# A change to a kernel

A Trainium2 kernel in Tile. Each change is traced through the code before it is run; then its result is given, and at the end why.

## The inputs

From the reference program:

~~~python
D_MODEL = 1024
BATCH = 1
SEQ = 256
DEPTH = 1
DEC_BATCH = 8
DEC_SEQ = 4
PAST_LEN = 256
PAGE_SIZE = 128
HEAD_DIM = 64
N_HEADS_SB = 8
N_HEADS_MOBA = 8
SB_WIDTH = N_HEADS_SB * HEAD_DIM
MOBA_WIDTH = N_HEADS_MOBA * HEAD_DIM
IN_WIDTH = 3 * SB_WIDTH + 3 * MOBA_WIDTH + 2 * D_MODEL
ROPE_DIM = HEAD_DIM // 4
ROPE_THETA = 500000.0
SB_Q_BLOCK = 128
MOBA_BLOCK = 256
MOBA_TOPK = 3
MOBA_Q_CHUNK = 16
N_GROUPS = 4
EXPERTS_PER_GROUP = 4
N_EXPERTS = N_GROUPS * EXPERTS_PER_GROUP
TOP_K_IN_GROUP = 2
D_EXPERT = 256
NORM_EPS = 1e-6
POOL_NUM = 5
POOL_DEN = 4
kernel_name = "stickbreak_moba_hiermoe_decode_step"
_drawn_inputs = setup_inputs
def setup_inputs(seed: int = 0) -> dict:
    key = jax.random.key(seed)
    ks = jax.random.split(key, 24)
    n_pages = PAST_LEN // PAGE_SIZE
    n_phys = (DEC_BATCH * n_pages * POOL_NUM) // POOL_DEN
    f32 = jnp.float32
    nrm = lambda k, shape, scale: jax.random.normal(k, shape, f32) * scale
    pool_shape = (DEPTH, n_phys, PAGE_SIZE, N_HEADS_SB, HEAD_DIM)
    pool_shape_m = (DEPTH, n_phys, PAGE_SIZE, N_HEADS_MOBA, HEAD_DIM)
    perm = jax.random.permutation(ks[6], n_phys)
    page_table = perm[:DEC_BATCH * n_pages].reshape(DEC_BATCH, n_pages).astype(jnp.int32)
    return {
        "x_prompt": nrm(ks[0], (BATCH, SEQ, D_MODEL), 1.0),
        "x_sample": nrm(ks[1], (DEC_BATCH, DEC_SEQ, D_MODEL), 1.0),
        "cache_sb_k": nrm(ks[2], pool_shape, 1.0),
        "cache_sb_v": nrm(ks[3], pool_shape, 1.0),
        "cache_moba_k": nrm(ks[4], pool_shape_m, 1.0),
        "cache_moba_v": nrm(ks[5], pool_shape_m, 1.0),
        "page_table": page_table,
        "g_mix": 1.0 + nrm(ks[7], (DEPTH, D_MODEL), 0.01),
        "w_in": nrm(ks[8], (DEPTH, D_MODEL, IN_WIDTH), D_MODEL ** -0.5),
        "w_proj_sb": nrm(ks[9], (DEPTH, SB_WIDTH, D_MODEL), SB_WIDTH ** -0.5),
        "w_proj_moba": nrm(ks[10], (DEPTH, MOBA_WIDTH, D_MODEL), MOBA_WIDTH ** -0.5),
        "w_out": nrm(ks[11], (DEPTH, D_MODEL, D_MODEL), D_MODEL ** -0.5),
        "g_ffn": 1.0 + nrm(ks[12], (DEPTH, D_MODEL), 0.01),
        "w_router_group": nrm(ks[13], (DEPTH, D_MODEL, N_GROUPS), D_MODEL ** -0.5),
        "b_router_group": nrm(ks[14], (DEPTH, N_GROUPS), 0.01),
        "w_router_expert": nrm(ks[15], (DEPTH, D_MODEL, N_EXPERTS), D_MODEL ** -0.5),
        "b_router_expert": nrm(ks[16], (DEPTH, N_EXPERTS), 0.01),
        "w_expert_gate": nrm(ks[17], (DEPTH, N_EXPERTS, D_MODEL, D_EXPERT), D_MODEL ** -0.5),
        "w_expert_up": nrm(ks[18], (DEPTH, N_EXPERTS, D_MODEL, D_EXPERT), D_MODEL ** -0.5),
        "w_expert_down": nrm(ks[19], (DEPTH, N_EXPERTS, D_EXPERT, D_MODEL), D_EXPERT ** -0.5),
        "g_final": 1.0 + nrm(ks[20], (D_MODEL,), 0.01),
    }
def setup_inputs(seed=0):
    import zlib
    import numpy as np
    out = dict(_drawn_inputs(seed))
    spreads = {}
    factors = {'b_router_expert': 6.313, 'g_final': 5.893}
    for name, (base, spread) in spreads.items():
        noise = np.random.default_rng([zlib.crc32(name.encode()), seed]).standard_normal(out[name].shape)
        drawn = base * np.exp(spread * noise) if base else spread * noise
        out[name] = __import__('jax').numpy.asarray(drawn.astype(out[name].dtype))
    for name, factor in factors.items():
        out[name] = (out[name] * factor).astype(out[name].dtype)
    return out
~~~

## The kernel

This version passes the check below. Parts that the changes do not touch are left out, as marked.

~~~python
from collections import deque
import numpy as np
import concourse.bass as bass
import concourse.tile as tile
from concourse import mybir
F32 = mybir.dt.float32
F32R = mybir.dt.float32r
BF16 = mybir.dt.bfloat16
I32 = mybir.dt.int32
AF = mybir.ActivationFunctionType
ALU = mybir.AluOpType
AX = mybir.AxisListType
PSUM = bass.MemoryType.PSUM
DRAM = bass.MemoryType.DRAM
D = 1024
NP_, NS = 256, 32
NT = NP_ + NS
NB, NQ = 8, 4
NH, HD = 8, 64
PAGE = 128
NPHYS = 20
NE, FE = 16, 256
CAP = 64
LATE = 5
NONE = 128 * LATE
EPS = 1e-6
NEG = -1e30
BIG = 32768
TW = (128, 128, 32)
def const_blob():
    p = np.arange(128)
    cols = {}
    cols["ident"] = np.eye(128)
    cols["strict"] = np.where(p[None, :] < p[:, None], 0.0, NEG)
    cols["incl"] = np.where(p[None, :] <= p[:, None], 0.0, NEG)
    b, q = p // 32, p % 4
    c = np.arange(4)
    cols["ns"] = np.where(c[None, :] < q[:, None], 0.0, NEG)
    cols["ni"] = np.where(c[None, :] <= q[:, None], 0.0, NEG)
    half = 8
    inv = np.float32(500000.0) ** (-np.arange(half, dtype=np.float32) / np.float32(half))
    for t in range(3):
        pos = (t * 128 + p if t < 2 else NP_ + p % 4).astype(np.float32)
        ang = (pos[:, None] * inv[None, :].astype(np.float32)).astype(np.float32)
        co, si = np.cos(ang), np.sin(ang)
        cols[f"rope{t}"] = np.concatenate([co, co, -si, si], axis=1)
    for g in range(2):
        cols[f"own{g}"] = (np.arange(8)[None, :] == (b + 4 * g)[:, None])
    cols["tri"] = (p[:, None] < p[None, :])
    cols["tok"] = np.concatenate([np.stack([p, np.full(128, 128 * t - BIG)], axis=1) for t in range(3)], axis=1)
    cols["pid2"] = p[:, None] % 64
    cols["io64"] = np.tile(1 + np.arange(64)[None, :], (128, 1))
    cols["g4"] = np.tile(np.arange(16)[None, :] // 4, (128, 1))
    cols["io16"] = np.tile(np.arange(16)[None, :], (128, 1))
    at, parts, off = {}, [], 0
    for k, v in cols.items():
        v = np.asarray(v, np.float32)
        at[k] = (off, off + v.shape[1])
        off += v.shape[1]
        parts.append(v)
    return np.ascontiguousarray(np.concatenate(parts, axis=1)), at
BLOB, AT = const_blob()
TC_ARGS = {"schedule_with_timeline_sim": True}
RINGS = (8, 5, 3, 3)
class Driver:
    def __init__(self):
        self.now = 0.0
        self.dense = deque()
        self.streams = []
    def spawn(self, gen, delay=0.0):
        self.streams.append([self.now + delay, gen])
    def add(self, gen):
        self.dense.append(gen)
    def step_dense(self):
        while self.dense:
            try:
                self.now += next(self.dense[0])
                return True
            except StopIteration:
                self.dense.popleft()
        return False
    def run(self, drain_dense=True):
        while True:
            for st in self.streams:
                if st[0] <= self.now:
                    try:
                        cost, lat = next(st[1])
                        self.now += cost
                        st[0] = self.now + lat
                    except StopIteration:
                        self.streams.remove(st)
                    break
            else:
                if not self.streams and not drain_dense:
                    return
                if self.step_dense():
                    continue
                if not self.streams:
                    return
                self.now = min(st[0] for st in self.streams)
def build(tc, I, O):
    nc = tc.nc
    V = nc.vector
    mm = nc.tensor.matmul
    cst = tc.alloc_tile_pool(name="cst", bufs=1)
    gt = tc.alloc_tile_pool(name="gt", bufs=2)
    wr = tc.alloc_tile_pool(name="wr", bufs=3)
    wp = tc.alloc_tile_pool(name="wp", bufs=3)
    gx = tc.alloc_tile_pool(name="gx", bufs=1)
    gy = tc.alloc_tile_pool(name="gy", bufs=1)
    at = tc.alloc_tile_pool(name="at", bufs=1)
    ps = tc.alloc_tile_pool(name="ps", bufs=4, space=PSUM)
    dr = tc.alloc_tile_pool(name="dr", bufs=1, space=DRAM)
    order = tc.manual_schedule(engines={mybir.EngineType.PE})
    order.__enter__()
    nc.scalar.preload_act_table_set("natural_log_exp_and_others")
    x2_d = dr.tile([NT, D + 4], F32, name="x2_d")
    y_d = dr.tile([NONE + 16, D], F32, name="y_d")
    NBUF = {"mm": 2, "at": 4, "ss": 1, "po": 1}
    def P(tag, name):
        return ps.tile([128, 512], F32, tag=tag, name=name, bufs=NBUF[tag])
    drv = Driver()
    xs = [at.tile([128, D], F32, tag="pg", name=f"xs{t}", bufs=5) for t in range(3)]
    blob = cst.tile([128, BLOB.shape[1]], F32, name="blob")
    gmix = cst.tile([128, 8], F32, name="gmix")
    ptb = cst.tile([128, 16], I32, name="ptb")
    nc.sync.dma_start(xs[0], I["x_prompt"][0:128, :])
    nc.scalar.dma_start(blob[:, 0:128], I["blob"][:, 0:128])
    nc.sync.dma_start(xs[1], I["x_prompt"][128:256, :])
    g8 = cst.tile([8, 128], F32, name="g8")
    nc.scalar.dma_start(g8, I["g_mix"].rearrange("(k p) -> k p", p=128))
    nc.sync.dma_start(xs[2][0:32], I["x_sample"])
    def cc(name):
        a, b = AT[name]
        return blob[:, a:b]
    ident = cc("ident")
    bfc = cst.tile([128, 128 * 3 + 4 * 2], BF16, name="bfc")
    identb = bfc[:, 0:128]
# ... lines 139 to 141 left out
    rst1 = cst.tile([128, 128 + NT], F32, name="rst1")
# ... lines 143 to 145 left out
    epst = cst.tile([128, 1], F32, name="epst")
    V.memset(epst, EPS)
    st = cst.tile([128, 3, 4], F32, name="st")
    def rstd_of(ss, out, n):
        nc.scalar.activation(out, ss, AF.Ln, bias=epst[:n], scale=1.0 / D)
        return nc.scalar.activation(out, out, AF.Exp, scale=-0.5)
    xTw = [gt.tile([128, 4 * NT], F32, tag="xT", name=f"xT{i}") for i in range(2)]
    xT = [t.rearrange("p (k t) -> p k t", k=4) for t in xTw]
    xTh = gy.tile([128, 8, NT], F32R, tag="th", name="xTh")
    xTl = gy.tile([128, 8, NT], F32R, tag="tl", name="xTl")
    rb = cst.tile([128, NT], F32, name="rb")
    rb8 = gx.tile([128, NT], F32, name="rb8")
    xsrc = [xs[0], xs[1], xs[2][0:32]]
    def warm(n, w):
        pt = P("mm", "warm")
        for _ in range(n):
            mm(pt[:, 0:w], ones[:, 0:128], rst1[:, 0:w], start=True, stop=True)
    raws, ring_after, later = {}, {}, {}
    def startup():
# ... lines 165 to 169 left out
        dg = [at.tile([128, 128], F32, tag="t2", name=f"dg{t}", bufs=5) for t in range(3)]
        junk = at.tile([128, D], F32, tag="pg", name="junk", bufs=5)
        pvs, xgs, xgt = [], [], []
        def place(i):
            kk, t = divmod(i, 3)
            return slice(4 * kk, 4 * kk + 4), slice(t * 128, t * 128 + TW[t]), TW[t]
        def square(t):
            n = TW[t]
            nc.scalar.activation(junk[:n], xsrc[t], AF.Square, accum_out=st[:n, t, 0:1])
            rstd_of(st[:n, t, 0:1], st[:n, t, 1:2], n)
        def diag(t):
            n = TW[t]
            V.tensor_scalar_mul(dg[t][:n, 0:n], ident[:n, 0:n], st[:n, t, 1:2])
        def keep_raw(i):
            ks, cols, n = place(i)
            V.tensor_copy(xT[i // 3][:, :, cols], pvs[i])
        def mul(i):
            ks, cols, n = place(i)
            if i < 3:
                xgt.append(at.tile([128, 1040], F32, tag="KT", name=f"xg{i}", bufs=4)[:, 0:1024].rearrange("p (k t) -> p k t", k=8))
            xgs.append(xgt[i % 3][:, ks, :])
            V.tensor_mul(xgs[i][:, :, 0:n], pvs[i], gmix[:, ks, None].broadcast_to([128, 4, n]))
        def high(i):
            ks, cols, n = place(i)
            nc.scalar.copy(xTh[:, ks, cols], xgs[i][:, :, 0:n])
        def low(i, eng):
            ks, cols, n = place(i)
            eng.tensor_sub(xTl[:, ks, cols], xgs[i][:, :, 0:n], xTh[:, ks, cols].bitcast(F32))
# ... lines 198 to 215 left out
        h = wp.tile([128, 8, 128], F32R, tag="wh", name="hi4")
# ... lines 217 to 223 left out
        l = wp.tile([128, 8, 128], F32R, tag="wl", name="li4")
# ... lines 225 to 239 left out
        pidx = cst.tile([128, NB], I32, name="pidx")
        for g in range(2):
            hs = slice(64 * g, 64 * g + 64)
            i = nc.gpsimd.tensor_scalar(pidx[hs], ptb[hs, g::2], float(PAGE // 2), cc("pid2")[hs], op0=ALU.mult, op1=ALU.add)
# ... lines 244 to 264 left out
    def raw(key, src, shape=(8, 256)):
        if key not in raws:
            t = wr.tile([128, *shape], F32, tag="raw", name=f"raw{key}")
# ... lines 268 to 277 left out
    def split_h(src, name, shape=(8, 128)):
        h = wp.tile([128, *shape], F32R, tag="wh", name=f"h{name}")
        nc.scalar.copy(h, src)
        return h
    def split_l(src, h, name, shape=(8, 128)):
        l = wp.tile([128, *shape], F32R, tag="wl", name=f"l{name}")
        V.tensor_sub(l, src, h.bitcast(F32))
        return l
    def split(src, name, shape=(8, 128)):
        if name in splits:
            return splits[name]
        h = split_h(src, name, shape)
        return h, split_l(src, h, name, shape)
    def held(h, l, mh, ml, o, ks=None):
        n = len(mh)
        ks = ks or range(n)
        for k in ks:
            mm(o, h[:, k, :], mh[k], start=(k == 0), stop=False)
            mm(o, h[:, k, :], ml[k], start=False, stop=False)
            yield 247.0
        for k in ks:
            mm(o, l[:, k, :], mh[k], start=False, stop=(k == n - 1))
            if k % 2:
                yield 247.0
    def ks_of(t, n):
        return [t[:, k, :] for k in range(n)]
    w_in = I["w_in"].rearrange("(k p) c -> p k c", p=128)
    def g1(ct, fin):
        c = ct // 2
        r = raw(f"i{c}", w_in[:, :, c * 256:(c + 1) * 256])
        with tc.issue_after(first[0].ins), tc.issue_after(first[1].ins):
            h, l = split(r[:, :, (ct % 2) * 128:(ct % 2) * 128 + 128], f"i{ct}")
        pt = P("mm", f"g{ct}")
        yield from held(h, l, ks_of(xTh, 8), ks_of(xTl, 8), pt[:, 0:NT])
        fin(pt[:, 0:NT])
    oT = [gy.tile([128, 4, NT], F32, name=f"oT{x}") for x in range(2)]
    gates = {}
    pad = []
    for i in range(3):
        t = at.tile([128, 384], F32, name=f"pad{i}")
# ... lines 318 to 320 left out
    S = [dict(), dict()]
    for x in range(2):
        S[x]["kT"] = at.tile([128, 4, NT], F32, tag="kT", name=f"kT{x}", bufs=2)
        S[x]["qT"] = at.tile([128, 4, NT], F32, tag="qT", name=f"qT{x}", bufs=2)
        S[x]["vn"] = at.tile([128, 3, 512], F32, tag="vn", name=f"vn{x}", bufs=2)
        S[x]["left"] = 12
    names = [("p_sbk", "p_sbv", "s_sbk", "s_sbv"), ("p_mk", "p_mv", "s_mk", "s_mv")]
    def store(dp, ds, j, nt):
        js = slice(j * 128, (j + 1) * 128)
        nc.sync.dma_start(O[dp].rearrange("(t p) c -> p t c", p=128)[:, :, js], nt[:, 0:2, :])
        nc.sync.dma_start(O[ds][:, js], nt[0:32, 2, :])
    def done(x):
        S[x]["left"] -= 1
        if S[x]["left"] == 0:
            drv.spawn(prompt_attn(x), (0.0, 500.0)[x])
            start_sample(x)
    def start_sample(x):
        if S[x]["left"] or (x == 1 and "through" not in S[0]):
            return
        Qb = at.tile([128, 4, NB, NH, NQ], F32, tag="Qb", name=f"Qb{x}")
        nc.gpsimd.memset(Qb, 0.0)
        for j in range(4):
            for s in range(2):
                nc.gpsimd.tensor_copy(Qb[64 * s:64 * s + 64, j, :, 2 * j + s, :],
                                      S[x]["qT"][64 * s:64 * s + 64, j, 256:NT].rearrange("p (b q) -> p b q", q=NQ))
        S[x]["Qb"] = Qb
        drv.spawn(sample_attn(x), (3904.0, 3300.0)[x])
    def to_nat(src, name):
        pt = P("at", f"nt{name}")
        pv = pt[:, 0:384].rearrange("p (t c) -> p t c", t=3)
        for t in range(3):
            nc.tensor.transpose(pv[:, t, :], src[:, t * 128:(t + 1) * 128], ident)
        return pv
    def k_plain(x, j):
        kT = S[x]["kT"]
        pt = P("at", f"ntk{x}{j}")
        pv = pt[:, 0:384].rearrange("p (t c) -> p t c", t=3)
        for t, a in enumerate((0, 128, NT - 128)):
            nc.tensor.transpose(pv[:, t, :], kT[:, j, a:a + 128], ident)
        nt = at.tile([128, 3, 128], F32, tag="nat", name=f"nk{x}{j}", bufs=4)
        nc.any.tensor_copy(nt[:, 0:2, :], pv[:, 0:2, :])
        nc.any.tensor_copy(nt[0:32, 2, :], pv[96:128, 2, :])
        store(names[x][0], names[x][2], j, nt)
        done(x)
        yield 270.0, 0.0
    def v_plain(x, j, src):
        pv = to_nat(src, f"v{x}{j}")
        vn = S[x]["vn"][:, :, j * 128:(j + 1) * 128]
        nc.any.tensor_copy(vn, pv)
        store(names[x][1], names[x][3], j, vn)
        done(x)
        yield 330.0, 0.0
# ... lines 373 to 375 left out
    def roped(x, j, src, isq):
        pv = to_nat(src, f"r{isq}{j}")
        nt = at.tile([128, 3, 128], F32, tag="nat", name=f"nr{isq}{j}", bufs=4)
        nc.any.tensor_copy(nt, pv)
        v = nt.rearrange("p t (h d) -> p t h d", d=HD)
        a = at.tile([128, 3, 2, 16], F32, tag="ra", name=f"ra{isq}{j}", bufs=2)
        b = at.tile([128, 3, 2, 16], F32, tag="rb", name=f"rb{isq}{j}", bufs=2)
        G = nc.vector
# ... lines 384 to 399 left out
    def next_pad():
        npad[0] += 1
        return pad[npad[0] % 3]
    def fin_k0(j):
        def fin(o):
            i = V.tensor_mul(S[0]["kT"][:, j, :], o, rb)
            if j == 0:
                first.append(i)
            with tc.issue_after(i.ins):
                for n in later[j]:
                    later["f"](n)
            drv.spawn(k_plain(0, j), 1620.0)
        return fin
    def fin_q0(j):
        def fin(o):
            V.tensor_mul(S[0]["qT"][:, j, :], o, rb8)
            done(0)
        return fin
    def fin_v(x, j):
        def fin(o):
            t = next_pad()
            V.tensor_mul(t[:, 0:NT], o, rb)
            drv.spawn(v_plain(x, j, t), 926.0)
        return fin
    def fin_r(x, j, isq):
        def fin(o):
            t = next_pad()
            V.tensor_mul(t[:, 0:NT], o, rb)
            drv.spawn(roped(x, j, t, isq), 712.0)
        return fin
    def fin_g(i):
        def fin(o):
            g = gx.tile([128, NT], F32, tag="g", name=f"gate{i}", bufs=18)
            V.tensor_mul(g, o, rb)
            gates[i] = g
        return fin
    def soft_sb(sc, w, resets, name):
        t = at.tile([128, 384], F32, tag="t1", name=f"t1{name}", bufs=2)
        nc.scalar.activation(t[:, :w], sc, AF.Abs)
        nc.scalar.activation(t[:, :w], t[:, :w], AF.Exp, scale=-1.0)
        nc.scalar.activation(t[:, :w], t[:, :w], AF.Ln, bias=1.0)
        s = at.tile([128, 384], F32, tag="t2", name=f"t2{name}", bufs=5)
        V.scalar_tensor_tensor(s[:, :w], sc, 0.0, t[:, :w], op0=ALU.max, op1=ALU.add)
        V.tensor_tensor_scan(out=t[:, :w][:, ::-1], data0=resets[:, ::-1], data1=s[:, :w][:, ::-1],
                             initial=0.0, op0=ALU.mult, op1=ALU.add)
        V.tensor_sub(s[:, :w], sc, t[:, :w])
        nc.scalar.activation(s[:, :w], s[:, :w], AF.Exp)
        return s
    last_exp = {}
    def soft_mx(sc, segs, name):
        s = at.tile([128, 384], F32, tag="t2", name=f"p{name}", bufs=5)
        m = at.tile([128, 4], F32, tag="m", name=f"m{name}", bufs=4)
        for i, (a, b) in enumerate(segs):
            V.tensor_reduce(m[:, i:i + 1], sc[:, a:b], axis=AX.X, op=ALU.max, negate=True)
            last_exp[name[0] == "s"] = nc.scalar.activation(s[:, a:b], sc[:, a:b], AF.Exp, bias=m[:, i:i + 1],
                                                            accum_out=m[:, 2 + i:3 + i])
        ns = len(segs)
        V.reciprocal(m[:, 2:2 + ns], m[:, 2:2 + ns])
        for i, (a, b) in enumerate(segs):
            V.tensor_scalar_mul(s[:, a:b], s[:, a:b], m[:, 2 + i:3 + i])
        return s
    def prompt_attn(x):
# ... lines 462 to 481 left out
        for i in range(5):
# ... lines 483 to 489 left out
            j = i - 1
            wait = max(0.0, t0[j] + lat - drv.now)
            if wait:
                yield 0.0, wait
# ... lines 494 to 510 left out
    def pages(src, b, name):
        t = at.tile([128, 1024], F32, tag="pg", name=name, bufs=5)
        nc.gpsimd.indirect_dma_start(out=t, out_offset=None, in_=src,
                                     in_offset=bass.IndirectOffsetOnAxis(ap=pidx[:, b:b + 1], axis=0),
                                     bounds_check=NPHYS * PAGE // 2 - 1, oob_is_err=False)
        return t.rearrange("p (c d) -> p c d", c=2)
    def sample_attn(x):
        ck, cv = (I["cache_sb_k"], I["cache_sb_v"]) if x == 0 else (I["cache_moba_k"], I["cache_moba_v"])
        kT, vn, Qb = S[x]["kT"], S[x]["vn"], S[x]["Qb"]
        for G in range(2):
            pt = P("ss", f"ss{x}{G}")
            KT = []
            for bb in range(4):
                b = 4 * G + bb
                kp = pages(ck, b, f"kp{x}{b}")
                kt = at.tile([128, 1040], F32, tag="KT", name=f"KT{x}{b}", bufs=4).rearrange("p (j t) -> p j t", j=4)
# ... lines 527 to 550 left out
            own = at.tile([128, 8, 4], F32, tag="own", name=f"own{x}{G}", bufs=2)
# ... lines 552 to 560 left out
            for c in range(2):
                for bb in range(4):
                    mm(po[32 * bb:32 * bb + 32, :], aT[:, c * 128 + 32 * bb:c * 128 + 32 * bb + 32], vps[bb][:, c, :],
                       start=False, stop=(c == 1))
            om = at.tile([128, 512], F32, tag="om", name=f"om{x}{G}")
            nc.any.tensor_copy(om, po)
            yield 2700.0, 3712.0
            pd = P("at", f"pd{x}{G}")
            for j in range(4):
                nc.tensor.transpose(pd[:, 120 * j:120 * j + 128], om[:, j * 128:(j + 1) * 128], ident)
            pv = pd.rearrange("p (j b h q) -> p j b h q", j=4, b=4, q=NQ)
            ov = oT[x][:, :, 256 + 16 * G:272 + 16 * G].rearrange("p j (b q) -> p j b q", q=NQ)
            for s in range(2):
                rs = slice(64 * s, 64 * s + 64)
                nc.any.tensor_copy(ov[rs], pv[rs, :, :, s, :])
            yield 430.0, 0.0
        if x == 0:
            S[0]["through"] = True
            start_sample(1)
    pidx = startup()
    for j in range(2, 4):
        drv.add(g1(4 + j, fin_k0(j)))
    for j in range(4):
        drv.add(g1(8 + j, fin_v(0, j)))
    for j in range(4):
        drv.add(g1(j, fin_q0(j)))
    for j in range(4):
        drv.add(g1(16 + j, fin_r(1, j, 0)))
    for j in range(4):
        drv.add(g1(12 + j, fin_r(1, j, 1)))
    for j in range(4):
        drv.add(g1(20 + j, fin_v(1, j)))
    for i in range(16):
        drv.add(g1(24 + i, fin_g(i)))
    drv.run()
    at.release()
    gz = tc.alloc_tile_pool(name="gz", bufs=1)
    xm = tc.alloc_tile_pool(name="xm", bufs=1, side="right")
    x2 = xm.tile([128, 3, D + 4], F32, name="x2")
    V.memset(x2[:, :, D:], 0.0)
    with tc.issue_after(last_exp[0].ins), tc.issue_after(last_exp[1].ins):
        for i in range(16):
            nc.scalar.activation(gates[i], gates[i], AF.Sigmoid)
    oTh = [gz.tile([128, 4, NT], F32R, name="oTh0"), gy.tile([128, 4, NT], F32R, tag="th", name="oTh1")]
    oTl = [gz.tile([128, 4, NT], F32R, name="oTl0"), gy.tile([128, 4, NT], F32R, tag="tl", name="oTl1")]
    def split_o(x):
        nc.scalar.copy(oTh[x], oT[x])
        V.tensor_sub(oTl[x], oT[x], oTh[x].bitcast(F32))
# ... lines 609 to 611 left out
    def proj(x, c4):
        r = raw(f"p{x}{c4 // 2}", wpr[x][:, :, c4 // 2 * 512:c4 // 2 * 512 + 512], (4, 512))
        h, l = split(r[:, :, c4 % 2 * 256:c4 % 2 * 256 + 256], f"p{x}{c4}", (4, 256))
        for i in range(2):
# ... lines 616 to 627 left out
            mh[ct] = gx.tile([128, NT], F32R, tag="g", name=f"mh{ct}", bufs=18)
            nc.scalar.copy(mh[ct], gates[ct])
            ml[ct] = gx.tile([128, NT], F32R, tag="g", name=f"ml{ct}", bufs=18)
            last_ml[ct] = V.tensor_sub(ml[ct], gates[ct], mh[ct].bitcast(F32))
    wro = xm.tile([128, 8, 24], F32, name="wro")
# ... lines 633 to 635 left out
    gffn = xm.tile([128, 8], F32, name="gffn")
    nc.sync.dma_start(gffn, I["g_ffn"].rearrange("(k p) -> p k", p=128))
    V.tensor_mul(wro, wro, gffn[:, :, None].broadcast_to([128, 8, 24]))
    br = xm.tile([128, 24], F32, name="br")
# ... lines 640 to 642 left out
    gpk = xm.tile([128, 8], F32, name="gpk")
# ... lines 644 to 646 left out
    trib = xm.tile([128, 128], BF16, name="trib")
    nc.gpsimd.tensor_copy(trib, cc("tri"))
    onesb = xm.tile([128, 128], BF16, name="onesb")
    nc.gpsimd.memset(onesb, 1.0)
    tokf = cc("tok").rearrange("p (t c) -> p t c", c=2)
    tokb = xm.tile([128, 3, 2], BF16, name="tokb")
    nc.gpsimd.tensor_copy(tokb, tokf)
    def out_weights(dt):
        c = dt // 2
        r = raw(f"o{c}", w_out[:, :, c * 256:(c + 1) * 256])
        return split(r[:, :, (dt % 2) * 128:(dt % 2) * 128 + 128], f"o{dt}")
# ... lines 658 to 671 left out
    def outp(dt):
        h, l = out_weights(dt)
        o = P("at" if dt % 2 else "mm", f"o{dt}")[:, 0:NT]
        yield from held(h, l, mh, ml, o)
        residual(dt, o)
    def residual(dt, o):
        xt = xT[dt // 4][:, dt % 4, :]
        V.tensor_add(xt, o, xt)
        sx = rb8 if dt else rb
        sq = nc.scalar.activation(sx, xt, AF.Square)
        if dt == 1:
            with tc.issue_after(sq.ins):
                nc.scalar.preload_act_table_set("natural_log_exp_and_others")
        if 0 < dt < 7:
            nc.gpsimd.tensor_add(rb, rb, sx)
        drv.spawn(back(dt, xt, sx), 900.0)
    def rows_out(cs):
        nc.sync.dma_start(x2_d[0:NP_, cs].rearrange("(t p) c -> p t c", p=128), x2[:, 0:2, cs])
        return nc.sync.dma_start(x2_d[NP_:NT, cs], x2[0:32, 2, cs])
    def sum_squares(sx, last):
        for t in range(3):
            n = TW[t]
            mm(lgp[:n, 72 + t:73 + t], sx[:, t * 128:t * 128 + n], ones[:, 0:1], start=False, stop=last,
               skip_group_check=True)
    def natural(t, c):
        n = TW[t]
        cs = slice(c * 512, (c + 1) * 512)
        pb = P("at", f"bk{t}{c}")
        for k in range(4):
            nc.tensor.transpose(pb[:n, k * 128:(k + 1) * 128], xT[c][:, k, t * 128:t * 128 + n], ident)
        nc.scalar.copy(xsp[t][:n, 0, cs], pb[:n])
        nc.scalar.copy(x2[:n, t, cs], pb[:n])
    def natural_low(t, c):
        n = TW[t]
        cs = slice(c * 512, (c + 1) * 512)
        V.tensor_sub(xsp[t][:n, 1, cs], x2[:n, t, cs], xsp[t][:n, 0, cs].bitcast(F32))
    def back(dt, xt, sx):
        if dt == 7:
            sum_squares(rb, False)
        for t in range(3):
            n = TW[t] if dt % 4 == 3 else 128
            a = dt % 4 * NT + t * 128
            mm(lgp[:n, t * 24:(t + 1) * 24], xTw[dt // 4][:, a:a + n], wro[:, dt, :], start=(dt == 0 and t == 0),
               stop=(dt == 7), skip_group_check=True)
        if dt == 7:
            sum_squares(sx, True)
        yield 400.0, 0.0
    rings = [tc.alloc_tile_pool(name="ring0", bufs=RINGS[0], side="right")]
    W = {}
    use = [(0, 0), (0, 1)]
    for pr in range(7):
        use += [(pr + 1, 0), (pr, 2), (pr + 1, 1)]
    parts = [(*u, i) for u in use + [(7, 2)] for i in range(2)]
    def ring_slot(n, name):
        slot, r = n % sum(RINGS), 0
        while slot >= RINGS[r]:
            slot -= RINGS[r]
            r += 1
        return rings[r].tile([128, 2048], F32, tag="raw" if r == 2 else "w", name=name)
    def ring_part(n):
        pr, kind, i = parts[n]
        e = 2 * pr + i
        t = ring_slot(n, f"w{pr}{kind}{i}")
        if kind == 2:
            W[pr, kind, i] = t.rearrange("p (k d) -> p k d", k=2)
            return [(W[pr, kind, i], I["w_expert_down"][e].rearrange("(p k) d -> p k d", k=2))]
        w = t.rearrange("p (g r) -> p g r", g=2)
        W[pr, kind, i] = t.rearrange("p (g k f) -> p g k f", g=2, k=4)
        rs = slice(1024 * kind, 1024 * kind + 1024)
        return [(w[:, g, :], I[wn][e].rearrange("(p k) f -> p (k f)", k=8)[:, rs])
                for g, wn in enumerate(("w_expert_gate", "w_expert_up"))]
    nload = [0]
    def ring_loads(n, eng=nc.sync):
        for _ in range(n):
            for dst, src in ring_part(nload[0]):
                eng.dma_start(dst, src)
            nload[0] += 1
# ... lines 749 to 755 left out
    rings += [tc.alloc_tile_pool(name="ring1", bufs=RINGS[1], side="right"), wr]
    drv.add(outp01())
    for dt in range(2, 8):
        drv.add(outp(dt))
    drv.run()
    ring_loads(RINGS[2])
    gx.release()
    wp.release()
    wk = tc.alloc_tile_pool(name="wk", bufs=1)
    rings.append(tc.alloc_tile_pool(name="ring3", bufs=RINGS[3], side="right"))
    mo = tc.alloc_tile_pool(name="mo", bufs=1)
    def s3(name, *dims, dt=F32):
        return mo.tile([128, 3, *dims], dt, name=name)
    def bc(ap, *dims):
        return ap.broadcast_to([128, 3, *dims])
    U32 = mybir.dt.uint32
    lg, gv, gi = s3("lg", 24), s3("gv", 8), s3("gi", 8, dt=U32)
    V.memset(lg, 0.0)
    xes = [wk.tile([128, D + 4], F32, name=f"xe{i}") for i in range(2)]
    for i in range(2):
        nc.gpsimd.memset(xes[i], 0.0)
    nc.gpsimd.dma_start(y_d[NONE:, :], xes[0][0:16, 0:D])
    ioi = mo.tile([128, 384], I32, tag="PT", name="ioi", bufs=2)
    nc.gpsimd.iota(ioi, pattern=[[1, 384]], base=0, channel_multiplier=0)
    io384 = wk.tile([128, 384], F32, name="io384")
    nc.gpsimd.tensor_copy(io384, ioi)
    hold = tc.manual_schedule(engines={mybir.EngineType.Activation, mybir.EngineType.DVE})
    hold.__enter__()
    nc.scalar.activation(x2[:, 0:2, D], lgp[:, 72:74], AF.Ln, bias=epst, scale=1.0 / D)
    nc.scalar.activation(x2[0:32, 2, D:D + 1], lgp[0:32, 74:75], AF.Ln, bias=epst[0:32], scale=1.0 / D)
    nc.scalar.activation(x2[:, :, D], x2[:, :, D], AF.Exp, scale=-0.5)
    xsp = [rings[3].tile([128, 2, D], F32R, tag="w", name=f"xsp{t}") for t in range(3)]
    for c in range(2):
        for t in range(3):
            natural(t, c)
        rows_out(slice(c * 512, c * 516 + 512))
    for t in range(3):
        n = TW[t]
        V.scalar_tensor_tensor(lg[:n, t, :], lgp[:n, t * 24:(t + 1) * 24], x2[:n, t, D:D + 1], br[:n],
                               op0=ALU.mult, op1=ALU.add)
    for t in range(3):
        V.max(gv[:, t, :], lg[:, t, 0:8])
# ... lines 798 to 807 left out
    OH = [s3("OH0", 16), s3("OH1", 16)]
# ... lines 809 to 813 left out
    cums = P("mm", "cums")
# ... lines 815 to 824 left out
    oh0 = mo.tile([128, 3, 2, CAP], F32R, tag="PT", name="oh0", bufs=2)
    onehot = [mo.tile([128, 16, CAP], BF16, tag="y" + "hhl"[t], name=f"oneh{t}", bufs=2) for t in range(3)]
    inv = wk.tile([128, 8], I32, name="inv")
    invf = wk.tile([128, 8], F32, name="invf")
    i1 = mo.tile([128, 8], F32, name="i1")
    pi = P("po", "inv")
    piv = pi[:, 0:16].rearrange("p (r c) -> p r c", c=2)
    pwv = pi[:, 32:80].rearrange("p (r c) -> p r c", c=6)
    xeTs, rsl = {}, {}
    def mark(t, e0, e1):
        V.tensor_tensor(onehot[t][:, e0:e1, :], posm[:, t, e0:e1, None].broadcast_to([128, e1 - e0, CAP]),
                        cc("io64")[:, None, :].broadcast_to([128, e1 - e0, CAP]), op=ALU.is_equal)
    def slots_of(t, pr):
        return onehot[t][:TW[t], 2 * pr:2 * pr + 2, :].rearrange("p e s -> p (e s)")
    def index_mm(p0, p1):
        for pr in range(p0, p1):
            for t in range(3):
                mm(piv[:, pr, :], slots_of(t, pr), tokb[:TW[t], t, :], start=(t == 0), stop=(t == 2))
    def index(p0, p1):
        rs = slice(p0, p1)
        V.tensor_scalar(i1[:, rs], piv[:, rs, 1], float(BIG), None, op0=ALU.add)
        V.tensor_add(inv[:, rs], piv[:, rs, 0], i1[:, rs])
        V.tensor_add(invf[:, rs], piv[:, rs, 0], i1[:, rs])
    def fetch(pr):
        return nc.gpsimd.indirect_dma_start(out=xes[pr % 2], out_offset=None, in_=x2_d[:, :],
                                            in_offset=bass.IndirectOffsetOnAxis(ap=inv[:, pr:pr + 1], axis=0),
                                            bounds_check=NT - 1, oob_is_err=False)
    def oh0_of(t):
        return oh0[:TW[t], t].rearrange("p e s -> p (e s)")
    def pick(c):
        po = P("at", f"xe0{c}")
        cs = slice(c * 512, c * 512 + 512)
        for j in range(2):
            for t in range(3):
                mm(po, oh0_of(t), xsp[t][:TW[t], j, cs], start=(j == 0 and t == 0), stop=(j == 1 and t == 2))
        nc.scalar.copy(xe0[:, cs], po)
    def turn_xe(xeT, xe, pr):
        xv = xe[:, 0:D].rearrange("t (p k) -> t k p", k=8)
        for kk in range(2):
            pv = P("at", f"xe{pr}{kk}").rearrange("p (k t) -> p k t", k=4)
            for k in range(4):
                nc.tensor.transpose(pv[:, k, :], xv[:, 4 * kk + k, :], ident)
            for a, b in (((0, 2), (2, 4)) if pr == 0 and kk == 0 else ((0, 4),)):
                ks = slice(4 * kk + a, 4 * kk + b)
                i = V.tensor_mul(xeT[:, ks, :], pv[:, a:b, :], gpk[:, ks, None].broadcast_to([128, b - a, 128]))
        return i
    for t in range(3):
        V.tensor_tensor(oh0[:, t], posm[:, t, 0:2, None].broadcast_to([128, 2, CAP]),
                        cc("io64")[:, None, :].broadcast_to([128, 2, CAP]), op=ALU.is_equal)
    for t, c in ((1, 0), (2, 0), (0, 1), (1, 1), (2, 1)):
        natural_low(t, c)
    for t in range(3):
        mark(t, 2, 6)
    xe0 = gt.tile([128, 4 * NT], F32, tag="xT", name="xe0")
    pick(0)
    pick(1)
    ring_loads(RINGS[3])
    xeTs[0] = gt.tile([128, 4 * NT], F32, tag="xT", name="xeT0")[:, 0:D].rearrange("p (k t) -> p k t", k=8)
    rsl[0] = mo.tile([128, 1], F32, tag="rsl", name="rsl0", bufs=3)
    turn_xe(xeTs[0], xe0, 0)
    def next_pairs():
        index_mm(1, 3)
        index(1, 3)
        fetch(1)
        fetch(2)
        for t in range(3):
            mm(pi[:, 16:17], oh0_of(t).bitcast(F32), x2[:TW[t], t, D:D + 1], start=(t == 0), stop=(t == 2))
        V.tensor_copy(rsl[0], pi[:, 16:17])
        for t in range(3):
            mark(t, 6, 16)
        slot_factors()
    def slot_factors():
        V.tensor_tensor(ge, lg[:, :, 0:4], bc(gv[:, :, 0:1], 4), op=ALU.subtract)
        V.tensor_tensor(el, el, bc(ev[:, :, 0:1], 16), op=ALU.subtract)
        V.tensor_tensor(ee, ev[:, :, 0:2], bc(ev[:, :, 0:1], 2), op=ALU.subtract)
        nc.scalar.activation(ge, ge, AF.Exp)
        nc.scalar.activation(el, el, AF.Exp)
        nc.scalar.activation(ee, ee, AF.Exp)
        nc.scalar.preload_act_table_set("silu_and_others")
        V.tensor_reduce(gs, ge, axis=AX.X, op=ALU.add)
        V.tensor_reduce(s4, el, axis=AX.X, op=ALU.add)
        V.reciprocal(gs, gs)
        V.reciprocal(s4, s4)
        V.tensor_tensor(ee, ee, bc(s4[:, :, None], 2), op=ALU.mult)
        V.tensor_reduce(es, ee, axis=AX.X, op=ALU.add)
        V.reciprocal(es, es)
        V.tensor_tensor(ee, ee, bc(gs[:, :, None], 2), op=ALU.mult)
        V.tensor_tensor(w2, ee, bc(es[:, :, None], 2), op=ALU.mult)
        V.tensor_tensor(cw, OH[0], bc(w2[:, :, 0:1], 16), op=ALU.mult)
        V.tensor_tensor(tmp, OH[1], bc(w2[:, :, 1:2], 16), op=ALU.mult)
        V.tensor_add(cw, cw, tmp)
        V.tensor_copy(cw3[:, :, :, 0], cw)
        V.tensor_sub(tmp, cw, cw3[:, :, :, 0])
        V.tensor_copy(cw3[:, :, :, 1], tmp)
        V.tensor_sub(cw3[:, :, :, 2], tmp, cw3[:, :, :, 1])
    ge, gs, ee, es, w2, s4 = s3("ge", 4), s3("gs"), s3("ee", 2), s3("es"), s3("w2", 2), s3("s4")
    cw, tmp, cw3 = s3("cw", 16), s3("tmp", 16), s3("cw3", 16, 3, dt=BF16)
    mxc = mo.tile([128, 1], F32, name="mxc")
    mxi = mo.tile([128, 1], I32, name="mxi")
    rows2 = s3("rows2", 2, dt=I32)
    wsl = wk.tile([128, 8], F32, name="wsl")
    def late_router():
        for t in range(3):
            mm(cums[:, 48:64], onesb[:TW[t], :], OHs[:TW[t], t, :], start=(t == 0), stop=(t == 2))
        index_mm(3, 8)
        index(3, 8)
        V.tensor_reduce(mxc, cums[:, 48:64], axis=AX.X, op=ALU.max)
        V.tensor_copy(mxi, mxc)
        V.tensor_scalar(tmp, posm, float(CAP) + 0.5, None, op0=ALU.is_ge)
        V.tensor_mul(cw, cw, tmp)
        token_rows()
        hold.__exit__(None, None, None)
    def token_rows():
        pk, row, ok = s3("pk", 2), s3("row", 2), s3("ok", 2)
        for i in range(2):
            V.tensor_mul(tmp, posm, OH[i])
            V.tensor_reduce(pk[:, :, i], tmp, axis=AX.X, op=ALU.add)
        V.scalar_tensor_tensor(row, ei[:, :, 0:2], float(CAP), pk, op0=ALU.mult, op1=ALU.add)
        V.tensor_scalar(ok, pk, CAP + 0.5, None, op0=ALU.is_lt)
        V.scalar_tensor_tensor(ok, ei[:, :, 0:2], 2 * LATE - 0.5, ok, op0=ALU.is_lt, op1=ALU.mult)
        V.scalar_tensor_tensor(row, row, -(NONE + 1.0), ok, op0=ALU.add, op1=ALU.mult)
        V.tensor_scalar(rows2, row, float(NONE), None, op0=ALU.add)
    def slot_weights():
        for pr in range(LATE, 8):
            for t in range(3):
                n = TW[t]
                mm(pwv[:, pr, :], slots_of(t, pr), cw3[:n, t, 2 * pr:2 * pr + 2, :].rearrange("p e c -> p (e c)"),
                   start=(t == 0), stop=(t == 2))
        for i in range(2):
            V.tensor_reduce(wsl[64 * i:64 * i + 64, LATE:], pwv[64 * i:64 * i + 64, LATE:, 3 * i:3 * i + 3], axis=AX.X,
                            op=ALU.add)
    cw_d = dr.tile([128, 3, NE], F32, name="cw_d")
    def overflow():
        cnt = nc.values_load(mxi[0:1, 0:1], min_val=0, max_val=NT)
        xnT = [mo.tile([128, 4, 128], F32, tag="yl", name=f"oxn{i}", bufs=2) for i in range(2)]
        wt = xes[1][:, 0:512].rearrange("p (k f) -> p k f", k=4)
        wdt = xes[1][:, 512:1024]
        hh = mo.tile([128, 256], F32, tag="h", name="ohh")
        hT = mo.tile([128, 256], F32, tag="hT", name="ohT")
        cwe = mo.tile([128, 2], F32, name="cwe")
        with tc.If(cnt > CAP):
            for t in range(3):
                n = TW[t]
                r = x2[:n, t, D:D + 1]
                nc.scalar.dma_start(xes[0][:n], x2_d[t * 128:t * 128 + n, :])
                for k in range(8):
                    pt = P("at", f"ox{t}{k}")
# ... lines 972 to 1002 left out
    gfb = []
    fz = xes[0][:, 0:D]
    def turn(pr):
        xeT = gt.tile([128, 4 * NT], F32, tag="xT", name=f"xeT{pr}")[:, 0:D].rearrange("p (k t) -> p k t", k=8)
        rsl[pr] = mo.tile([128, 1], F32, tag="rsl", name=f"rsl{pr}", bufs=3)
        i = turn_xe(xeT, xes[pr % 2], pr)
        with tc.issue_after(i.ins):
            V.tensor_copy(rsl[pr], xes[pr % 2][:, D:D + 1])
        xeTs[pr] = xeT
    def up(pr):
        pt = P("mm", f"gu{pr}")
        if pr == 6:
            gfb.append(ring_slot(52, "gfb")[:, 0:D])
            nc.sync.dma_start(gfb[0], I["g_final"][None, :].broadcast_to([128, D]))
        for k in range(8):
            if pr == 7 and k == 0:
                add_rows(1)
                add_rows(0)
            for i in range(2):
                mm(pt[64 * i:64 * i + 64, :], xeTs[pr][:, k, 64 * i:64 * i + 64], W[pr, k // 4, i][:, :, k % 4, :],
                   start=(k == 0), stop=(k == 7))
            if pr == 0 and k == 1:
                next_pairs()
            if pr == 0 and k == 5:
                late_router()
            if k == (3 if pr else 6) and pr < 7:
                turn(pr + 1)
                if pr + 3 < 8:
                    fetch(pr + 3)
            if pr == 1 and k == 5:
                slot_weights()
            yield 920.0
# ... lines 1035 to 1037 left out
        h = mo.tile([128, 256], F32, tag="h", name=f"h{pr}")
        nc.scalar.activation(h, pt[:, 0:256], AF.Silu, scale=rsl[pr])
        if pr == 7:
            tc.keep_in_program_order(nc.scalar.preload_act_table_set("natural_log_exp_and_others"))
        V.scalar_tensor_tensor(h, pt[:, 256:512], rsl[pr], h, op0=ALU.mult, op1=ALU.mult)
        drv.spawn(down(pr, h), 1922.0)
    kept, last, yg, y32 = [], [], [], []
    def down(pr, h):
# ... lines 1046 to 1052 left out
        hT = mo.tile([128, 2, 128], F32, tag="hT", name=f"hT{pr}")
# ... lines 1054 to 1056 left out
        if pr >= LATE:
            PT = mo.tile([128, 384], F32R, tag="PT", name=f"PT{pr}", bufs=2)
            V.tensor_scalar(PT, io384, invf[:, pr:pr + 1], None, op0=ALU.is_equal)
        yield 220.0, 770.0
        ys, pds = [], []
        if LATE <= pr < 7:
            if not y32:
                y32.append(ring_slot(51, "y32")[:, 0:D])
            y = y32[0]
        for c in range(2):
# ... lines 1067 to 1071 left out
            if pr == 7 and c == 1:
                y1 = mo.tile([128, 512], F32, tag="yh", name="y71", bufs=2)
                nc.scalar.activation(y1, pd, AF.Copy, scale=wsl[:, pr:pr + 1])
                ys.append((y1,))
                yield 1850.0, 0.0
                continue
            if pr < LATE:
                yc = mo.tile([128, 512], F32, tag=("yh", "yl")[c], name=f"y{pr}{c}", bufs=2)
                nc.scalar.copy(yc, pd)
                nc.gpsimd.dma_start(y_d[128 * pr:128 * pr + 128, c * 512:(c + 1) * 512], yc)
                yield 1850.0, 0.0
                continue
            yh = mo.tile([128, 512], F32R, tag="yh", name=f"yh{pr}{c}", bufs=2)
            high = nc.scalar.activation(yh, pd, AF.Copy, scale=wsl[:, pr:pr + 1])
            yl = mo.tile([128, 512], F32R, tag="yl", name=f"yl{pr}{c}", bufs=2)
            V.scalar_tensor_tensor(yl, pd, wsl[:, pr:pr + 1], yh.bitcast(F32), op0=ALU.mult, op1=ALU.subtract)
            if pr == 6 and c:
                add_rows(2)
            ys.append((yh, yl))
            pds.append(pd)
            yield 1850.0, 0.0
        if pr < LATE:
            if pr == LATE - 1:
                drv.spawn(gathered())
            return
        if pr < 7:
# ... lines 1098 to 1110 left out
    def gathered():
        last.append(tc.manual_schedule(engines={mybir.EngineType.Activation, mybir.EngineType.DVE}))
        last[0].__enter__()
        g = [ring_slot(48 + t, f"yg{t}") for t in range(3)]
        for t in (1, 0, 2):
            for i in range(2):
                nc.gpsimd.indirect_dma_start(out=g[t][:TW[t], i * D:(i + 1) * D], out_offset=None, in_=y_d[:, :],
                                             in_offset=bass.IndirectOffsetOnAxis(ap=rows2[:TW[t], t, i:i + 1], axis=0),
                                             bounds_check=NONE + 15, oob_is_err=False)
        yg.extend(g)
        yield 0.0, 0.0
    def add_rows(t):
        n = TW[t]
        for i in range(2):
            V.scalar_tensor_tensor(x2[:n, t, 0:D], yg[t][:n, i * D:(i + 1) * D], w2[:n, t, i:i + 1], x2[:n, t, 0:D],
                                   op0=ALU.mult, op1=ALU.add)
    def combine(pr, PT, ys):
        for c in range(2):
            for t in (1, 0, 2):
                if pr < 7 and t == 2:
                    continue
                n = TW[t]
                pq = P("at", f"pq{pr}{t}{c}")
                sel = PT[:, t * 128:(t + 1) * 128]
                for n_, y in enumerate(ys[c]):
                    mm(pq, sel if len(ys[c]) > 1 else sel.bitcast(F32), y, start=(n_ == 0), stop=(y is ys[c][-1]))
                cs = slice(c * 512, (c + 1) * 512)
                V.tensor_add(x2[:n, t, cs], x2[:n, t, cs], pq[:n])
                if pr == 7:
                    final_square(t, c)
# ... lines 1141 to 1149 left out
    def final_square(t, c):
        n = TW[t]
        junk = gt.tile([128, 4 * NT], F32, tag="xT", name=f"fj{t}{c}")[:, 0:512]
        nc.scalar.activation(junk[:n], x2[:n, t, c * 512:(c + 1) * 512], AF.Square, accum_out=st[:n, t, c:c + 1])
        if t == 1:
            nc.gpsimd.tensor_tensor(fz[:, c * 512:(c + 1) * 512], x2[:, t, c * 512:(c + 1) * 512], gfb[0][:, c * 512:(c + 1) * 512], op=ALU.mult)
        if c:
            V.tensor_scalar(st[:n, t, 2:3], st[:n, t, 0:1], 1.0 / D, EPS, op0=ALU.mult, op1=ALU.add)
            nc.scalar.activation(st[:n, t, 3:4], st[:n, t, 1:2], AF.Ln, bias=st[:n, t, 2:3], scale=1.0 / D)
            nc.scalar.activation(st[:n, t, 3:4], st[:n, t, 3:4], AF.Exp, scale=-0.5)
# ... lines 1160 to 1174 left out
    for pr in range(8):
# ... lines 1176 to 1188 left out
_IN_SHAPES = {
# ... lines 1190 to 1197 left out
_OUT_SHAPES = [
# ... lines 1199 to 1204 left out
def kernel(**inputs):
# ... lines 1206 to 1212 left out
    for name, a in arrays.items():
        I[name[3:]] = nc.dram_tensor(name, a.shape, mybir.dt.from_np(a.dtype), kind="ExternalInput").ap()
    for name, shape, _ in _OUT_SHAPES:
        O[name] = nc.dram_tensor(f"out_{name}", shape, F32, kind="ExternalOutput").ap()
# ... lines 1217 to 1221 left out
~~~

## The check

Each version is built for the chip and then run in the instruction-level simulator with its race detector on. The run must end, and the outputs must be finite and agree with the reference within bounds. A version can fail by a data race, a semaphore race, a deadlock, NaN or inf, wrong values, a read of memory that it has not written, or a refusal by the build. The simulator fills memory that was never written with NaN and refuses most reads of bytes that still belong to an earlier tile. Tile gives a tile its slot at its first write; tiles of one tag take their slots in the order in which the code first writes them, while other ready work may be reordered; a deadlock over slots is found when the kernel is built.

## Change 1, to the kernel above

~~~diff
--- before.py
+++ after.py
@@ -49,6 +49,7 @@
     cols["tri"] = (p[:, None] < p[None, :])
     cols["tok"] = np.concatenate([np.stack([p, np.full(128, 128 * t - BIG)], axis=1) for t in range(3)], axis=1)
     cols["pid2"] = p[:, None] % 64
+    cols["yrow"] = np.concatenate([2 * (p[:, None] + 128 * np.arange(LATE)[None, :]) + c for c in range(2)], axis=1)
     cols["io64"] = np.tile(1 + np.arange(64)[None, :], (128, 1))
     cols["g4"] = np.tile(np.arange(16)[None, :] // 4, (128, 1))
     cols["io16"] = np.tile(np.arange(16)[None, :], (128, 1))
@@ -115,7 +116,7 @@
     order.__enter__()
     nc.scalar.preload_act_table_set("natural_log_exp_and_others")
     x2_d = dr.tile([NT, D + 4], F32, name="x2_d")
-    y_d = dr.tile([NONE + 16, D], F32, name="y_d")
+    y_d = dr.tile([NONE, D], F32, name="y_d")
     NBUF = {"mm": 2, "at": 4, "ss": 1, "po": 1}
     def P(tag, name):
         return ps.tile([128, 512], F32, tag=tag, name=name, bufs=NBUF[tag])
@@ -582,8 +583,17 @@
         drv.add(g1(4 + j, fin_k0(j)))
     for j in range(4):
         drv.add(g1(8 + j, fin_v(0, j)))
+    zero = at.tile([128, 512], F32, tag="om", name="zero")
+    nc.gpsimd.memset(zero, 0.0)
+    def clear():
+        for pr in range(LATE):
+            for c in range(2):
+                nc.sync.dma_start(y_d[128 * pr:128 * pr + 128, c * 512:(c + 1) * 512], zero)
+        yield 0.0
     for j in range(4):
         drv.add(g1(j, fin_q0(j)))
+        if j == 1:
+            drv.add(clear())
     for j in range(4):
         drv.add(g1(16 + j, fin_r(1, j, 0)))
     for j in range(4):
@@ -774,7 +784,6 @@
     xes = [wk.tile([128, D + 4], F32, name=f"xe{i}") for i in range(2)]
     for i in range(2):
         nc.gpsimd.memset(xes[i], 0.0)
-    nc.gpsimd.dma_start(y_d[NONE:, :], xes[0][0:16, 0:D])
     ioi = mo.tile([128, 384], I32, tag="PT", name="ioi", bufs=2)
     nc.gpsimd.iota(ioi, pattern=[[1, 384]], base=0, channel_multiplier=0)
     io384 = wk.tile([128, 384], F32, name="io384")
@@ -878,18 +887,18 @@
     xe0 = gt.tile([128, 4 * NT], F32, tag="xT", name="xe0")
     pick(0)
     pick(1)
+    for t in range(3):
+        mm(pi[:, 16:17], oh0_of(t).bitcast(F32), x2[:TW[t], t, D:D + 1], start=(t == 0), stop=(t == 2))
     ring_loads(RINGS[3])
     xeTs[0] = gt.tile([128, 4 * NT], F32, tag="xT", name="xeT0")[:, 0:D].rearrange("p (k t) -> p k t", k=8)
     rsl[0] = mo.tile([128, 1], F32, tag="rsl", name="rsl0", bufs=3)
+    V.tensor_copy(rsl[0], pi[:, 16:17])
     turn_xe(xeTs[0], xe0, 0)
+    index_mm(1, 3)
     def next_pairs():
-        index_mm(1, 3)
         index(1, 3)
         fetch(1)
         fetch(2)
-        for t in range(3):
-            mm(pi[:, 16:17], oh0_of(t).bitcast(F32), x2[:TW[t], t, D:D + 1], start=(t == 0), stop=(t == 2))
-        V.tensor_copy(rsl[0], pi[:, 16:17])
         for t in range(3):
             mark(t, 6, 16)
         slot_factors()
@@ -922,6 +931,8 @@
     mxc = mo.tile([128, 1], F32, name="mxc")
     mxi = mo.tile([128, 1], I32, name="mxi")
     rows2 = s3("rows2", 2, dt=I32)
+    yrf = mo.tile([128, LATE], F32, name="yrf")
+    yro = mo.tile([128, 2, LATE], I32, name="yro")
     wsl = wk.tile([128, 8], F32, name="wsl")
     def late_router():
         for t in range(3):
@@ -933,6 +944,10 @@
         V.tensor_scalar(tmp, posm, float(CAP) + 0.5, None, op0=ALU.is_ge)
         V.tensor_mul(cw, cw, tmp)
         token_rows()
+        for i in range(2):
+            hs = slice(64 * i, 64 * i + 64)
+            V.tensor_scalar(yrf[hs], cums[hs, 48 + i:48 + 2 * LATE:2], cc("pid2")[hs], float(BIG), op0=ALU.is_le, op1=ALU.mult)
+        V.tensor_tensor(yro, yrf[:, None, :].broadcast_to([128, 2, LATE]), cc("yrow").rearrange("p (c r) -> p c r", c=2), op=ALU.add)
         hold.__exit__(None, None, None)
     def token_rows():
         pk, row, ok = s3("pk", 2), s3("row", 2), s3("ok", 2)
@@ -942,8 +957,9 @@
         V.scalar_tensor_tensor(row, ei[:, :, 0:2], float(CAP), pk, op0=ALU.mult, op1=ALU.add)
         V.tensor_scalar(ok, pk, CAP + 0.5, None, op0=ALU.is_lt)
         V.scalar_tensor_tensor(ok, ei[:, :, 0:2], 2 * LATE - 0.5, ok, op0=ALU.is_lt, op1=ALU.mult)
-        V.scalar_tensor_tensor(row, row, -(NONE + 1.0), ok, op0=ALU.add, op1=ALU.mult)
-        V.tensor_scalar(rows2, row, float(NONE), None, op0=ALU.add)
+        V.scalar_tensor_tensor(row, row, -(BIG + 1.0), ok, op0=ALU.add, op1=ALU.mult)
+        V.tensor_scalar(rows2, row, float(BIG), None, op0=ALU.add)
+        V.tensor_mul(w2, w2, ok)
     def slot_weights():
         for pr in range(LATE, 8):
             for t in range(3):
@@ -1021,7 +1037,7 @@
             for i in range(2):
                 mm(pt[64 * i:64 * i + 64, :], xeTs[pr][:, k, 64 * i:64 * i + 64], W[pr, k // 4, i][:, :, k % 4, :],
                    start=(k == 0), stop=(k == 7))
-            if pr == 0 and k == 1:
+            if pr == 0 and k == 0:
                 next_pairs()
             if pr == 0 and k == 5:
                 late_router()
@@ -1078,7 +1094,9 @@
             if pr < LATE:
                 yc = mo.tile([128, 512], F32, tag=("yh", "yl")[c], name=f"y{pr}{c}", bufs=2)
                 nc.scalar.copy(yc, pd)
-                nc.gpsimd.dma_start(y_d[128 * pr:128 * pr + 128, c * 512:(c + 1) * 512], yc)
+                nc.gpsimd.indirect_dma_start(out=y_d.rearrange("r (c d) -> (r c) d", c=2),
+                                             out_offset=bass.IndirectOffsetOnAxis(ap=yro[:, c, pr:pr + 1], axis=0),
+                                             in_=yc, in_offset=None, bounds_check=2 * NONE - 1, oob_is_err=False)
                 yield 1850.0, 0.0
                 continue
             yh = mo.tile([128, 512], F32R, tag="yh", name=f"yh{pr}{c}", bufs=2)
@@ -1116,7 +1134,7 @@
             for i in range(2):
                 nc.gpsimd.indirect_dma_start(out=g[t][:TW[t], i * D:(i + 1) * D], out_offset=None, in_=y_d[:, :],
                                              in_offset=bass.IndirectOffsetOnAxis(ap=rows2[:TW[t], t, i:i + 1], axis=0),
-                                             bounds_check=NONE + 15, oob_is_err=False)
+                                             bounds_check=NONE - 1, oob_is_err=False)
         yg.extend(g)
         yield 0.0, 0.0
     def add_rows(t):
~~~

### Trace

1. Hunks in order.
   - `cols["yrow"]`: ten more blob columns (2 halves × LATE=5), value 2*(p+128r)+c.
   - `y_d` shrinks from 656 to 640 rows.
   - `zero` (tag "om", pool `at`) is memset, and `clear()` makes ten sync DMAs into `y_d`.
   - The DMA that zeroed `y_d[NONE:]` goes.
   - The `rsl[0]` matmuls and copy, and `index_mm(1, 3)`, move ahead of `next_pairs`.
   - `yrf` and `yro` are new; `late_router` fills them.
   - `token_rows` uses BIG instead of NONE and masks `w2`.
   - `next_pairs()` moves from k=1 to k=0.
   - The `y_d` store becomes an indirect scatter. The gather bound becomes 639.

2. Blob and `yrow`. The concatenation puts c=0 in columns 0..4 and c=1 in columns 5..9, and `rearrange("p (c r) -> p c r", c=2)` reads it that way. For p=127, r=4, c=1 the value is 2*639+1 = 1279, equal to `2 * NONE - 1`. `AT` follows the new offsets. The load of the remaining blob columns is in left-out startup lines.

3. Could `zero` deadlock against `om`? Tag "om" has one slot. `zero` is first written by a memset before `drv.run()`, and `clear()` sits in the FIFO `drv.dense` after `fin_q0(1)`. `start_sample(0)` needs `S[0]["left"] == 0`, which needs `fin_q0(3)` and so comes after `clear`. The first `om` therefore follows every reader of `zero` in code order, and its slot frees when the ten DMAs end. No cycle. The ten blocks cover rows 0..639 and both halves, so every byte of `y_d` has a writer.

4. Moved `rsl[0]` matmuls. They read `oh0` (written by the DVE `is_equal` above) and `x2[:, t, D]` (written by the Exp above; `pick` already depends on the same `oh0`). All in bank `pi`: the group at column 16 starts and stops, then `V.tensor_copy(rsl[0], ...)`, then `index_mm(1, 3)` at columns 2..5. The Trainium skill says a `first_mm` clears only bits across the bank, not data; no group is open across another, so the copied and later-read data stays. PE writes beside a DVE read in one bank are a collision hazard, but Tile serialises same-bank accesses by two engines within a tensor. DVE order is copy, then `turn_xe` multiplies; PE order is the rsl matmuls, the `turn_xe` transposes, then `index_mm`. The DVE copy waits only on earlier PE work. No cycle.

5. `index_mm(1, 3)` needs one-hots of experts 2..5. `mark(t, 2, 6)` is printed before `pick(0)`. Closed. `index(1, 3)` in `next_pairs` reads what these matmuls wrote; the shift to k=0 only moves it after two PE instructions of `up(0)`.

6. `yrf`. `cums[hs, 48 + i:48 + 2 * LATE:2]` is, for i=0, columns 48,50,52,54,56, and for i=1, columns 49,...,57: five each. `onesb` makes the counts equal on all partitions. `is_le` against `pid2` asks count ≤ slot number, so slot s is empty when count ≤ s: count 3 keeps slots 0,1,2. Empty slots give BIG. One PSUM input with a pointer scalar and start partitions alike is legal on DVE. `yro` broadcasts `yrf` over c and adds `yrow`; the largest value is 32768+1279, exact in fp32. Both halves of `yrf` are written before `yro` reads them.

7. Scatter. `late_router` runs at k=5 of `up(0)`; `down(0)` is spawned after `up(0)` ends, so `yro` is written first. Used rows 2r+c are unique within one DMA, as the skill's DMA page demands of a scatter. Skipped ones exceed 1279. The ordering of clear, scatter and gather on `y_d` follows from Tile tracking the same DRAM tile. Closed.

8. `token_rows`. With ok=1: (row - 32769) + 32768 = row - 1; since `posm` counts from one, expert 3, position 1 gives 193-1 = 192 = 64*3. With ok=0: 0 + 32768. Previously ok=0 gave row 640, inside `bounds_check=NONE + 15` and holding zeros, so every partition of the gather destination was written. Now 32768 is above 639.
   Is the destination row still written? `oob_is_err=False` skips it. The passing code relies on that same skip in `fetch`, where empty slots index out of range, but there `xes` is memset beforehand.

9. Who writes those skipped rows of `g[t]`? `g = [ring_slot(48 + t, f"yg{t}") ...]` makes fresh tiles. RINGS sum to 19; 48 % 19 = 10, so t=0,1,2 fall at index 10..12, in ring1 (five slots from index 8). `parts` has 2*24 = 48 entries, so loads 29, 30 and 31 held those ring positions: expert weights. The six gathers are the only writers of `yg` in the printed lines; no memset of `g` was added.
   Which rows are skipped? `ok` also requires `ei` < 9.5. Experts 10..15 span the rest of group 2 and all of group 3. Any token routed to group 3 has both picks ≥ 12, so both halves of its partition are skipped. Among 288 tokens such a token is practically certain.

10. The read. `add_rows(t)` takes `yg[t][:n, i * D:(i + 1) * D]` in full for n = 128 or 32, with scalar `w2[:n, t, i:i + 1]`. `V.tensor_mul(w2, w2, ok)` makes the factor 0, and 0 times a finite old weight is 0, so the arithmetic would come out right. Does the mask avoid the read? No: `scalar_tensor_tensor` streams the operand whatever the scalar is. The bytes belong to weight tiles 29..31, whose slots were handed to `yg`. The check refuses most reads of bytes that still belong to an earlier tile, and would meet NaN only where nothing was ever written. A doubt remains: a simulator that counts the whole indirect destination as written would let it through.

11. Remaining places. `w2` is masked after `slot_factors` has formed `cw`, so `slot_weights` is not altered, and late pairs keep their weights. The overflow body is partly left out. `gathered` is spawned after `down(4)`, long after `rows2`. All `y_d` rows read have a slot filled by the scatter, or zeros.

12. Weighing. Index arithmetic, slot order, PSUM use and DRAM coverage close. One fault stands: the removed zero row leaves skipped gather rows with no writer, and `add_rows` reads them, first in `add_rows(2)` during `down(6)`. It depends on routing, not on the schedule. The forecast is a refused read of an earlier tile's bytes, with the doubt in step 10.

Verdict before the run: it reads memory that it has not written, or goes out of bounds (chance of passing: 36 in 100).

### Result

The version passed the check. It also gave the right result on a Trainium2 chip.

## Why change 1 passed

A near version was refused by the build:

~~~text
AssertionError: indirect_dma_start: the indexed AP [[1024, 640], [1, 512]] (in_ when in_offset is given, out when out_offset is given) must be contiguous. The chip reads each indexed row at base + index * (product of the sizes after the offset axis) and ignores the AP's strides. Index a contiguous view instead, for example flatten the tensor and multiply the indices by the real row stride.
  line 1227, in kernel: build(tc, I, O)
  line 1186, in build: drv.run()
  line 88, in run: cost, lat = next(st[1])
  line 1088, in down: nc.gpsimd.indirect_dma_start(out=y_d[:, c * 512:(c + 1) * 512],
~~~

From that version to this one (the hunks that bear on the fault; one other is left out):

~~~diff
--- before.py
+++ after.py
@@ -50,5 +50,5 @@
     cols["tok"] = np.concatenate([np.stack([p, np.full(128, 128 * t - BIG)], axis=1) for t in range(3)], axis=1)
     cols["pid2"] = p[:, None] % 64
-    cols["yrow"] = p[:, None] + 128 * np.arange(LATE)[None, :]
+    cols["yrow"] = np.concatenate([2 * (p[:, None] + 128 * np.arange(LATE)[None, :]) + c for c in range(2)], axis=1)
     cols["io64"] = np.tile(1 + np.arange(64)[None, :], (128, 1))
     cols["g4"] = np.tile(np.arange(16)[None, :] // 4, (128, 1))
@@ -924,5 +933,5 @@
     rows2 = s3("rows2", 2, dt=I32)
     yrf = mo.tile([128, LATE], F32, name="yrf")
-    yro = mo.tile([128, LATE], I32, name="yro")
+    yro = mo.tile([128, 2, LATE], I32, name="yro")
     wsl = wk.tile([128, 8], F32, name="wsl")
     def late_router():
@@ -939,5 +948,5 @@
             hs = slice(64 * i, 64 * i + 64)
             V.tensor_scalar(yrf[hs], cums[hs, 48 + i:48 + 2 * LATE:2], cc("pid2")[hs], float(BIG), op0=ALU.is_le, op1=ALU.mult)
-        V.tensor_tensor(yro, yrf, cc("yrow"), op=ALU.add)
+        V.tensor_tensor(yro, yrf[:, None, :].broadcast_to([128, 2, LATE]), cc("yrow").rearrange("p (c r) -> p c r", c=2), op=ALU.add)
         hold.__exit__(None, None, None)
     def token_rows():
@@ -1086,7 +1095,7 @@
                 yc = mo.tile([128, 512], F32, tag=("yh", "yl")[c], name=f"y{pr}{c}", bufs=2)
                 nc.scalar.copy(yc, pd)
-                nc.gpsimd.indirect_dma_start(out=y_d[:, c * 512:(c + 1) * 512],
-                                             out_offset=bass.IndirectOffsetOnAxis(ap=yro[:, pr:pr + 1], axis=0),
-                                             in_=yc, in_offset=None, bounds_check=NONE - 1, oob_is_err=False)
+                nc.gpsimd.indirect_dma_start(out=y_d.rearrange("r (c d) -> (r c) d", c=2),
+                                             out_offset=bass.IndirectOffsetOnAxis(ap=yro[:, c, pr:pr + 1], axis=0),
+                                             in_=yc, in_offset=None, bounds_check=2 * NONE - 1, oob_is_err=False)
                 yield 1850.0, 0.0
                 continue
~~~

The riskiest rewrite is the `y_d` scatter. The near version indexed `out=y_d[:, c * 512:(c + 1) * 512]`, whose AP was `[[1024, 640], [1, 512]]`. The build's message gives the deciding rule: the chip multiplies the index by the product of the sizes after the offset axis, here 512, and ignores the stride 1024. Row r would have started at 512r + 512c, since the base already holds the column offset, instead of 1024r + 512c.

Now `y_d.rearrange("r (c d) -> (r c) d", c=2)` is contiguous, 1280 rows of 512. `yrow` holds 2r + c, `yro` carries one column set per half, and the bound is `2 * NONE - 1` = 1279. Index 2r + c lands at 1024r + 512c. Empty slots get at least 32768 and are skipped.

The other risk is the gather: `rows2` is 32768 for unused picks, so those rows of `yg` are skipped. `V.tensor_mul(w2, w2, ok)` sets their factor to 0, and the slots' previous contents, expert weights, are finite, so `add_rows` adds 0. The simulator likely counts the whole indirect destination as written; the message does not concern this. The chip run gave the right result with this code. A version without the mask is not run.

The trace in hindsight. Step 10 went wrong. It read "The bytes belong to weight tiles 29..31, whose slots were handed to `yg`" as a refusal, assuming that a skipped row leaves its bytes with the earlier tile. That was not established: the gather names the whole `out=g[t][:TW[t], i * D:(i + 1) * D]` as its destination, and step 10 itself noted that a checker could count all of it as written. The step's own arithmetic, a zero factor on finite old weights, already showed that the values stay right, and `V.tensor_mul(w2, w2, ok)` is there for exactly those rows. Step 12 then ranked the doubtful refusal as the fault. It also misplaced the first read: `down(6)` is spawned with a delay of 1922.0, so if `up(7)` is queued right behind `up(6)` (that loop is left out), its `add_rows(1)` and `add_rows(0)` at k == 0 come before `add_rows(2)` in `down(6)`.

Step 7 closed the scatter on uniqueness and range without asking how the index is turned into an address. The flattened view and the factor 2 in `yrow` show why the address holds. The slot counts in step 9 (48 % 19 = 10, loads 29 to 31) recount correctly.

To carry over. For an indirect DMA on part of a row, check that the indexed view is contiguous and that the indices count rows of that view. Where skipped gather rows feed a later read, check for a zero factor and finite old contents before calling the read a fault.
